# Transformer layers with latent and sparse attention and routed experts

A Trainium2 kernel in Tile, and a series of changes to it. Each change is traced through the code, then its result is given.

The kernel runs a 256-token block through an attention and feed-forward stage and then through layers with latent attention, sparse attention and a mixture of experts. Many matmul operands are split into high and low parts, and TensorE accumulates the products in PSUM tiles of tag `A` (four slots) and tag `H` (two slots). In the routed path, ranking matmuls give each token a slot number, `gather` fills `xg`, and eight expert pairs run `gate_up`, `slot_rows`, `down` and `combine`, which adds into the two `total` tiles on top of the rows of `xp`. Expert weights arrive by DMA into a ring and into the shared SBUF tags `act`, `hl` and `pp`, as `Experts.pump` and `KINDS` direct. Tile derives the semaphores from the accesses to tiles, while `pin` additionally keeps named instructions in program order.

## The kernel

This version passes the check below. Parts that the changes do not touch are left out, as marked.

~~~python
from contextlib import ExitStack
import ml_dtypes
import numpy as np
import concourse.bass as bass
import concourse.tile as tile
from concourse import mybir
from concourse.masks import make_identity
F32 = mybir.dt.float32
F32R = mybir.dt.float32r
BF16 = mybir.dt.bfloat16
I32 = mybir.dt.int32
AF = mybir.ActivationFunctionType
ALU = mybir.AluOpType
AX = mybir.AxisListType
PSUM = bass.MemoryType.PSUM
T = 256
D = 1024
KD = D // 128
DFF = 2816
NF = DFF // 128
WINDOWS = (2, 4, 8, 16)
EPS = 1e-6
NEG = -1e30
ALPHA = 4.0 ** 0.25
RING = 56 * 1024
SPAN = ((0, 128), (128, 256))
def body(tc, a, out, dbg=None, upto=None):
# ... lines 28 to 30 left out
    const = ctx.enter_context(tc.tile_pool(name="const", bufs=1))
    wp = ctx.enter_context(tc.tile_pool(name="wp", bufs=1))
    psum = ctx.enter_context(tc.tile_pool(name="psum", bufs=1, space=PSUM))
    ring = wp.ring(RING, name="ring")
    def A(name, shape=(128, 512)):
        return psum.tile(list(shape), F32, tag="A", name=name, bufs=4)
    def H(name, shape=(128, 2, 512)):
        return psum.tile(list(shape), F32, tag="H", name=name, bufs=2)
    def act(name, dt=F32, shape=(128, KD, T)):
        return wp.tile(list(shape), dt, tag="act", name=name, bufs=10)
    def hl8(name, dt=F32R, shape=(128, 2, 1024)):
        return wp.tile(list(shape), dt, tag="hl", name=name, bufs=5)
    def pp8(name, dt=F32, shape=(128, 2, 1024)):
        return wp.tile(list(shape), dt, tag="pp", name=name, bufs=2)
    def t2(name, shape=(128, 384), dt=F32):
        return wp.tile(list(shape), dt, tag="t2", name=name, bufs=4)
    def t1(name, shape=(128, T), dt=F32):
        return wp.tile(list(shape), dt, tag="t1", name=name, bufs=2)
    def pin(i):
        return tc.keep_in_program_order(i)
    def mm(o, l, r, start, stop):
        return te.matmul(o, lhsT=l, rhs=r, start=start, stop=stop, skip_group_check=True)
    def mm3(o, wh, wl, xh, xl, start, stop):
        mm(o, wh, xh, start, False)
        mm(o, wh, xl, False, False)
        return mm(o, wl, xh, False, stop)
    def transposed(o, x, start):
        te.matmul(o, lhsT=x, rhs=ident, is_transpose=True, start=start, stop=False, skip_group_check=True)
    def lo_of(dst, src, hi, eng=None):
        return (eng or ve).tensor_tensor(out=dst, in0=src, in1=hi.bitcast(F32), op=ALU.subtract)
    def split(raw, shape=(1024,), eng=None, tile_=hl8, scale=1.0):
        t = tile_("hl", F32R, (128, 2, 1024))
        n = int(np.prod(shape))
        hi, lo = (t[:, i, 0:n] for i in range(2))
        if len(shape) == 2:
            hi, lo = (v.rearrange("p (a b) -> p a b", b=shape[1]) for v in (hi, lo))
        if raw is not None:
            se.activation(hi, raw, AF.Copy, scale=scale)
            HI["lo"] = lo_of(lo, raw, hi, eng)
        return hi, lo
    HI = {}
    def keep_warm(n, dst):
        for _ in range(n):
            te.transpose(dst, ident, ident)
    behind = const.tile([128, 3], F32, name="behind")
    def after(i, col):
        ve.tensor_scalar(behind[:, i:i + 1], col, 1.0, 1.0, op0=ALU.max, op1=ALU.min)
    def table(func, col):
        se.activation(warm[:, 1:2], col, func, scale=0.0, bias=epsc[0:1, 0:1])
    epsc = const.tile([128, 2], F32, name="epsc")
    ve.memset(epsc[:, 0:1], EPS)
    ve.memset(epsc[:, 1:2], 1e-5 / ALPHA ** 2)
    warm = const.tile([1, 8], F32, name="warm")
    ident = const.tile([128, 128], F32, name="ident")
    make_identity(nc, ident)
    identb = const.tile([128, 128], BF16, name="identb")
    ge.tensor_copy(identb, ident)
    idg = const.tile([128, 192], F32R, name="idg")
# ... lines 89 to 95 left out
    W = {}
    def load(name, src, shape):
        t = ring.tile(list(shape), F32, name=name)
        sy.dma_start(t, src)
        W[name] = t
    rows = t2("rows", (128, 4, 128))
    VO, n_row = {}, [0, 0, 0, 0]
    def add_rows(key, src, b, r):
        ge.dma_start(rows[n_row[b]:n_row[b] + r, b], src.rearrange("(r c) -> r c", c=128))
        VO[key] = (b, n_row[b])
        n_row[b] += r
# ... lines 107 to 119 left out
    for c in range(4):
        for u in range(4):
            if c == u == 0:
                t = W["in00"] = ring.tile([128, 2, 1024], F32, name="in00")
# ... lines 124 to 141 left out
    vg = const.tile([128, 8], F32, name="vg")
# ... lines 143 to 148 left out
    def pre(seq, i, ahead=2, scale=1.0):
        for name, j in seq[pre.done:i + ahead + 1]:
            HI[name, j] = split(W[name][:, j], scale=scale)
        pre.done = max(pre.done, min(i + ahead + 1, len(seq)))
# ... lines 153 to 180 left out
    vec = const.tile([128, 86], F32, name="vec")
# ... lines 182 to 190 left out
    CV = VO["conv_b"][1], v0[3]
# ... lines 192 to 198 left out
    def cload(name, shape, src, dt=F32, eng=None):
        t = const.tile(list(shape), dt, name=name)
        (eng or ge).dma_start(t, src)
        return t
# ... lines 203 to 222 left out
    rw = const.tile([128, (KD + 1) * 16], F32, name="rw")
# ... lines 224 to 227 left out
    st = const.tile([128, 2, 4], F32, name="st")
    rstd1 = const.tile([128, 2], F32, name="rstd1")
# ... lines 230 to 249 left out
    def tm_evac(c, acc):
        for tt in range(2):
            for h in range(2):
                d = qk[:, tt, h * 512:h * 512 + 512] if c == 0 else (vt, ut)[h][:, tt]
                se.activation(d, acc[tt][h], AF.Copy, scale=rstd1[:, tt:tt + 1])
# ... lines 255 to 271 left out
    QT, KT = qkT[:, 0:4], qkT[:, 4:8]
    att = act("att", F32R)
    att_h, att_l = att[:, 0:4], att[:, 4:8]
    rr = const.tile([128, 2, 16], F32, name="rr")
    sm = const.tile([128, 4, 4, 4], F32, name="sm")
    def qk_norm():
# ... lines 278 to 283 left out
        for tt in range(2):
            z = qk[:, tt].rearrange("p (h d) -> p h d", d=64)
            ve.tensor_tensor(out=z, in0=z, in1=rr[:, tt, :, None].to_broadcast([128, 16, 64]), op=ALU.mult)
            for i in range(2):
                ge.tensor_tensor(out=z[:, 8 * i:8 * i + 8], in0=z[:, 8 * i:8 * i + 8],
                                 in1=qkg[:, i, None, :].to_broadcast([128, 8, 64]), op=ALU.mult)
            tmp = t2("rot", (128, 4, 16, 8))
            x1, x2 = z[:, :, 0:8], z[:, :, 8:16]
            co, si = (cs1[:, tt, i, None, :].to_broadcast([128, 16, 8]) for i in range(2))
            ve.tensor_tensor(out=tmp[:, 0], in0=x1, in1=co, op=ALU.mult)
            ve.tensor_tensor(out=tmp[:, 1], in0=x2, in1=si, op=ALU.mult)
            ve.tensor_tensor(out=tmp[:, 2], in0=x2, in1=co, op=ALU.mult)
            ve.tensor_tensor(out=tmp[:, 3], in0=x1, in1=si, op=ALU.mult)
            ve.tensor_tensor(out=x1, in0=tmp[:, 0], in1=tmp[:, 1], op=ALU.subtract)
            ve.tensor_tensor(out=x2, in0=tmp[:, 2], in1=tmp[:, 3], op=ALU.add)
    def qk_transposes():
        for i, dst in enumerate((QT, KT)):
            pt = H("pt", (128, 4, T))
            for tt in range(2):
                for j in range(4):
                    c0 = i * 512 + j * 128
                    te.transpose(pt[:, j, tt * 128:(tt + 1) * 128], qk[:, tt, c0:c0 + 128], ident)
            se.activation(dst, pt, AF.Copy)
    def pair_of(t):
        return t[:, 0], t[:, 1]
    def softmax_heads(S, n_, scale, nscale, values, hi, lo):
        m = sm[:, n_ % 4].rearrange("p f (h t) -> p f h t", t=2)
        P, PT = (v[:, 0:768].rearrange("p (h c) -> p h c", h=2) for v in pair_of(pp8("P")))
        for tt, (c, n) in enumerate(SPAN):
            most = ve.tensor_reduce(out=m[:, 0, :, tt], in_=S[:, :, c:c + n], axis=AX.X, op=ALU.max)
        if isinstance(scale, float):
            ve.tensor_scalar(m[:, 1], m[:, 0], nscale, None, op0=ALU.mult)
        else:
            ve.tensor_tensor(out=m[:, 1], in0=m[:, 0], in1=nscale[:, None, :].to_broadcast([128, 2, 2]), op=ALU.mult)
        for tt, (c, n) in enumerate(SPAN):
            for i in range(2):
                se.activation(P[:, i, c:c + n], S[:, i, c:c + n], AF.Exp,
                              scale=scale if isinstance(scale, float) else scale[:, tt:tt + 1],
                              bias=m[:, 1, i, tt:tt + 1], accum_out=m[:, 2, i, tt:tt + 1])
        ve.reciprocal(m[:, 3], m[:, 2])
        for tt, (c, n) in enumerate(SPAN):
            done = ve.tensor_tensor(out=P[:, :, c:c + n], in0=P[:, :, c:c + n],
                                    in1=m[:, 3, :, tt:tt + 1].to_broadcast([128, 2, n]), op=ALU.mult)
        for i in range(2):
            for b in range(3):
                te.transpose(S[:, i, 128 * b:128 * b + 128], P[:, i, 128 * b:128 * b + 128], ident)
        for i in range(2):
            if i == 0:
                se.activation(PT[:, i], S[:, i, 0:384], AF.Copy)
            else:
                ve.tensor_copy(PT[:, i], S[:, i, 0:384])
        o = S[:, :, 384:512]
        for i in range(2):
            mm(o[64 * i:64 * i + 64, 0], values(0, i), PT[:, i, 0:128], True, True)
        for i in range(2):
            mm(o[64 * i:64 * i + 64, 1], values(0, i), PT[:, i, 128:256], True, False)
        for i in range(2):
            mm(o[64 * i:64 * i + 64, 1], values(1, i), PT[:, i, 256:384], False, True)
        hi, lo = (v.rearrange("p (t c) -> p t c", t=2) for v in (hi, lo))
        se.activation(hi, o, AF.Copy)
        lo_of(lo, o, hi)
        return done, most
    def causal(S):
        for i in range(2):
            for c in (0, 256):
                mm(S[:, i, c:c + 128], identb, at.maskb[:, c:c + 128], False, True)
    def attn1_scores(j):
        S = H("sc")
        for i in range(2):
            r = slice(64 * i, 64 * i + 64)
            mm(S[:, i, 0:128], QT[r, j, 0:128], KT[r, j, 0:128], True, False)
        for i in range(2):
            r = slice(64 * i, 64 * i + 64)
# ... lines 357 to 360 left out
    def pool_mix():
        pm = act("pm", F32R)
        pmx[0] = pm[:, 0:4], pm[:, 4:8]
        for gg in range(2):
            pp = H("pool")
            for b in range(2):
                g = 2 * gg + b
                o, o2 = pp[:, b, 0:T], pp[:, b, T:2 * T]
                u0, u1 = (ut[:, s, g * 128:(g + 1) * 128] for s in range(2))
                mm(o[:, 0:144], u0, band[:, g, 0:144], True, False)
                mm(o[:, 128:256], u1, band[:, g, 144:272], False, True)
                ps = t2("ps", (128, T))
                se.activation(ps, o, AF.Copy)
# ... lines 374 to 400 left out
    def rowbb():
        return at.rowb[:, None, :].to_broadcast([128, 2, T])
    gates = [None, None]
    def gate_evac(c):
        def f(b, ps):
            g = gates[c][:, 2 * b:2 * b + 2]
            ve.tensor_tensor(out=g, in0=ps, in1=rowbb(), op=ALU.mult)
            for i in range(2):
                j = 2 * b + i
                se.activation(gates[c][:, j], gates[c][:, j], AF.Sigmoid, bias=V("b_gate", 8 * c + j))
        return f
    mix = [None, None]
    def pool_evac(b, ps):
        ve.tensor_tensor(out=gates[1][:, 2 * b:2 * b + 2], in0=ps, in1=gates[1][:, 2 * b:2 * b + 2], op=ALU.mult)
# ... lines 415 to 449 left out
    def heads1():
        for j in range(4):
            S = attn1_scores(j)
            softmax_heads(S, j, 0.125, -0.125, lambda s, i: vt[:, s, (2 * j + i) * 64:(2 * j + i) * 64 + 64],
                          att_h[:, j], att_l[:, j])
# ... lines 455 to 465 left out
    UP = {}
    def up_split(i, ss=(0, 1)):
        c, o = divmod(i, 2)
        for s in ss:
            UP[i, s] = split(W[f"up{c}{s}"][:, :, o * 128:o * 128 + 128], (KD, 128))
# ... lines 471 to 476 left out
    def row_of(cols):
        pr = A("prow", (128, T))
        for tt in range(2):
            te.transpose(pr[:, tt * 128:(tt + 1) * 128], cols[:, tt:tt + 1].to_broadcast([128, 128]), ident)
        ve.tensor_copy(at.rowb, pr)
# ... lines 482 to 499 left out
    DN, ACTV = {}, {}
    def down_split(k):
        c, o = divmod(k, 2)
        with tc.issue_after(last[0].ins), tc.issue_after(last[1].ins):
            DN[k] = split(W[f"down{c}"][:, o], tile_=act)
    UB = [None]
# ... lines 506 to 535 left out
    def down(k, js=range(8)):
        wh, wl = DN[k]
        ac = ACTV[k]
        for j in js:
            o = yT[j // 2][:, j % 2]
            s = slice(j * 128, (j + 1) * 128)
            mm(o, wh[:, s], ac[:, 0], k == 0 and j % 2 == 0, False)
            mm(o, wh[:, s], ac[:, 1], False, False)
            mm(o, wl[:, s], ac[:, 0], False, k == NF - 1)
# ... lines 545 to 568 left out
    ovf = const.tile([128, 2], F32, name="ovf")
    flag = const.tile([1, 1], I32, name="flag")
    m8 = const.tile([128, 2, 8], F32, name="m8")
    R = const.tile([128, 11, 32], F32, name="R")
    selb = const.tile([128, 2, 16], BF16, name="selb")
    gcol = const.tile([128, 8], F32, name="gcol")
    rn = const.tile([128, 4, 4], F32, name="rn")
    def layer_loads(l, again=False):
        def cols(n, c0, c1):
            load(f"{n}{l}", a["w_in_2"][l, :, c0:c1].rearrange("(k p) f -> p k f", p=128), (128, KD, c1 - c0))
        t = W[f"wi{l}"] = ring.tile([128, KD, 296], F32, name=f"wi{l}")
# ... lines 580 to 591 left out
    KINDS = "rraaaaaarrrrrpphhhhh" + "a" + "rrrraaaaaarrrpphhhhh" * 4
    class Experts:
        def __init__(self, l):
            self.l, self.n, self.final = l, 0, []
            self.todo = [(p, m, h, e) for p in range(8) for m in range(3) for h in range(2) for e in range(2)]
            self.todo[2:10] = self.todo[4:10] + self.todo[2:4]
        def pump(self, n):
            while self.n < min(n, len(self.todo)):
                p, m, h, e = self.todo[self.n]
                shape = [128, 4, 512] if m < 2 else [128, 2, D]
                kind = KINDS[self.n]
                name = f"e{self.l}{p}{m}{h}{e}"
                if p == m == 0:
                    self.n += 2
                    for b in range(2):
                        for e in range(2):
                            t = ring.tile([128, 2, 512], F32, name=name)
                            c0 = 512 * h + 256 * b
                            sy.dma_start(t, a["w_gate_2"][self.l, e, c0:c0 + 256].rearrange("(k p) f -> p k f", p=128))
                            for k in range(2):
                                W[f"e{self.l}00{h}{e}", 2 * b + k] = t[:, k]
                    continue
                if kind == "r":
                    t = ring.tile(shape, F32, name=name)
                else:
                    t = dict(a=act, h=hl8, p=pp8)[kind](name, F32, shape)
                src = a[("w_gate_2", "w_up_2", "w_down_2")[m]][self.l, 2 * p + e]
                src = src.rearrange("(k p) f -> p k f" if m < 2 else "(p k) f -> p k f", p=128)[:, shape[1] * h:shape[1] * (h + 1)]
                if p < 6:
                    sy.dma_start(t, src)
                elif p == 7 and m == 2:
                    self.final.append((t, src))
                    if len(self.final) == 4:
                        for c in (slice(0, 768), slice(768, D)):
                            for t_, s_ in self.final:
                                sy.dma_start(t_[:, :, c], s_[:, :, c])
                elif e:
                    for i in range(2):
                        s = slice(i * shape[1] // 2, (i + 1) * shape[1] // 2)
                        for t_, s_ in (self.last, (t, src)):
                            sy.dma_start(t_[:, s], s_[:, s])
                self.last = t, src
                for k in range(shape[1]):
                    W[name, k] = t[:, k]
                self.n += 1
# ... lines 637 to 647 left out
    def some_stats(parts, s6=None, i=0):
        if s6 is None:
            s6 = const.tile([128, 3, 6], F32, name="s6", tag="s6", bufs=2)
        for j, part in enumerate(parts):
            pin(ve.bn_stats(s6[:, i + j], part))
        return s6
    def layer_norm_stats(parts, s6=None):
        n = 3 if s6 else len(parts)
        s6 = s6 or some_stats(parts)
        mv = const.tile([128, 5], F32, name="mv", tag="mv", bufs=2)
# ... lines 658 to 661 left out
    def normalise(dst, src, mv, eng):
        if eng is se:
            ve.scalar_tensor_tensor(out=mv[:, 4:5], in0=mv[:, 0:1], scalar=-1.0, in1=mv[:, 3:4], op0=ALU.mult, op1=ALU.mult)
            se.activation(dst, src, AF.Identity, scale=mv[:, 3:4], bias=mv[:, 4:5])
        else:
            ve.tensor_scalar(dst, src, mv[:, 0:1], mv[:, 3:4], op0=ALU.subtract, op1=ALU.mult)
    def layer(l, xT, xh, xl, general=False):
        ex = Experts(l)
        def wcol(c, n):
            for g, c0, c1 in (("wa", 0, 672), ("wb", 672, 1184), ("wd", 1184, 1312), ("wi", 1312, 1608)):
                if c < c1:
                    return W[f"{g}{l}"][:, :, c - c0:c - c0 + n]
        iq2, ik2 = act("iq2", F32R, (128, 2, 2, T)), t2("ik2", (128, 2, T), F32R)
        SQ = act("SQ")
# ... lines 676 to 694 left out
        WS, PS = {}, {}
# ... lines 696 to 702 left out
        def proj(i, ahead=1):
            for q in range(ahead + 1):
                prep(i + q)
            if i not in PS:
                both = (0, 1) if i == 0 else (i,)
                for q in both:
                    PS[q] = A("prj", (128, T))
                for k in range(KD):
                    for q in both:
                        wh, wl = WS[q]
                        PS["last"] = mm3(PS[q], wh[:, k], wl[:, k], xh[:, k], xl[:, k], k == 0, k == KD - 1)
            n, j, _ = tiles[i]
            ps = PS[i]
            if n == "iq":
                se.activation(iq2[:, j, 0], ps, AF.Copy)
                lo_of(iq2[:, j, 1], ps, iq2[:, j, 0])
            elif n == "ikdk":
                for k2, p in ((ik2, ps[0:64]), (dk2, ps[64:128])):
                    for r in (slice(0, 64), slice(64, 128)):
                        se.activation(k2[r, 0], p, AF.Copy)
                        lo_of(k2[r, 1], p, k2[r, 0])
            elif n == "dq":
                se.activation(dq2[:, j, 0], ps, AF.Copy)
                lo_of(dq2[:, j, 1], ps, dq2[:, j, 0])
            elif n in dest:
                se.activation(dest[n](j), ps, AF.Copy)
            else:
                o = j + (3 if n == "kva" else 0)
                g = V(f"qn{l}" if n == "qa" else f"kvn{l}", j)
                se.activation(nh[:, o], ps, AF.Copy, scale=g)
                ve.scalar_tensor_tensor(out=nl[:, o], in0=ps, scalar=g, in1=nh[:, o].bitcast(F32), op0=ALU.mult, op1=ALU.subtract)
                se.activation(SQ[:, o], ps, AF.Square)
                if j == 1:
                    ge.tensor_tensor(out=SQ[:, o], in0=SQ[:, o], in1=SQ[:, o - 1], op=ALU.add)
# ... lines 737 to 749 left out
        IS = {}
        def index_scores(g):
# ... lines 752 to 757 left out
            S = IS[g]
# ... lines 759 to 761 left out
            for b, h in enumerate(hs):
                for tt, (c, n) in enumerate(SPAN):
                    ve.scalar_tensor_tensor(out=score[:, c:c + n], in0=rl[:, b, c:c + n], scalar=at.dvw[:, tt, 96 + h:97 + h],
                                            in1=(score if h else at.maskb)[:, c:c + n], op0=ALU.mult, op1=ALU.add)
        def key_rope():
            r = slice(64, 128)
            pk = A("pkr", (128, 2, T))
            kt = [t1(f"ktmp{i}")[r] for i in range(2)]
            for i in range(2):
                mm(pk[r, i], at.rep[0:32, i], tmx[0:32, :], i == 0, True)
            for i in range(2):
                ve.tensor_tensor(out=kt[i], in0=pk[r, i], in1=at.krot[r, i], op=ALU.mult)
            ve.tensor_tensor(out=kt[0], in0=kt[0], in1=kt[1], op=ALU.add)
            for i in range(2):
                se.activation(kx[r, 4 * i:4 * i + 4], kt[0][:, None, :].to_broadcast([64, 4, T]), AF.Copy)
        selm = t2("selm", (128, 384), BF16)
        def best_keys():
            for r in range(8):
                for tt, (c, n) in enumerate(SPAN):
                    ve.max(out=m8[:, tt], in_=score[:, c:c + n])
                    ve.match_replace(out=score[:, c:c + n], in_to_replace=m8[:, tt], in_values=score[:, c:c + n], imm_value=-3e38)
            ve.tensor_scalar(score, score, -2e38, NEG, op0=ALU.is_gt, op1=ALU.mult)
            ve.tensor_tensor(out=selm, in0=score, in1=at.maskb, op=ALU.add)
        def latent_stats():
            ps = A("ssq", (128, 4))
            for i, (o, n) in enumerate(((0, 3), (3, 2))):
                for tt in range(2):
                    for k in range(1, n):
                        mm(ps[:, 2 * i + tt:2 * i + tt + 1], SQ[:, o + k, tt * 128:(tt + 1) * 128], one, k == 1, k == n - 1)
            se.activation(rn[:, 0, 0:2], ps[:, 0:2], AF.Sqrt, scale=1.0 / 384, bias=epsc[:, 0:1])
            se.activation(rn[:, 0, 2:4], ps[:, 2:4], AF.Sqrt, scale=1.0 / 256, bias=epsc[:, 0:1])
            table(AF.Exp, rn[0:1, 0, 2:3])
            ve.reciprocal(rn[:, 1], rn[:, 0])
            ve.tensor_scalar(rn[:, 2, 0:2], rn[:, 1, 0:2], 96 ** -0.5, None, op0=ALU.mult)
            ve.tensor_scalar(rn[:, 2, 2:4], rn[:, 1, 2:4], 1 / ALPHA, None, op0=ALU.mult)
            ve.tensor_scalar(rn[:, 3], rn[:, 1], -(96 ** -0.5), None, op0=ALU.mult)
        def key_row():
            pr = A("prk", (128, T))
            for tt in range(2):
                te.transpose(pr[:, tt * 128:(tt + 1) * 128], rn[:, 1, 2 + tt:3 + tt].to_broadcast([128, 128]), ident)
            ve.tensor_copy(at.rowb, pr)
        def keys():
            ukh, ukl = split(W[f"uk{l}"].rearrange("p k f -> p (k f)"))
            pk = [A("knp", (128, 2, T)) for _ in range(2)]
            for jj in range(2):
                for i in range(2):
                    for k in range(2):
                        c = k * 512 + (2 * jj + i) * 128
                        mm3(pk[jj][:, i], ukh[:, c:c + 128], ukl[:, c:c + 128], nh[:, 3 + k], nl[:, 3 + k], k == 0, k == 1)
            key_row()
            for jj in range(2):
                for i in range(2):
                    ve.tensor_tensor(out=kx[0:64, 4 * jj + i:4 * jj + 4:2], in0=pk[jj][64 * i:64 * i + 64],
                                     in1=at.rowb[0:64, None, :].to_broadcast([64, 2, T]), op=ALU.mult)
        def values_():
            uvh, uvl = split(W[f"uv{l}"].rearrange("p k f -> p (k f)"))
            for tt in range(2):
                ps = A("vps")
                for k in range(2):
                    c = slice(k * 512, k * 512 + 512)
                    t_ = slice(tt * 128, tt * 128 + 128)
                    mm(ps, nh[:, 3 + k, t_], uvh[:, c], k == 0, False)
                    mm(ps, nh[:, 3 + k, t_], uvl[:, c], False, False)
                    mm(ps, nl[:, 3 + k, t_], uvh[:, c], False, k == 1)
                se.activation(vm[:, tt], ps, AF.Copy, scale=rn[:, 2, 2 + tt:3 + tt])
        def queries(g):
            qu = W[f"qu{l}"].rearrange("p k (h c) -> p k h c", c=96)[:, :, 2 * g:2 * g + 2]
            hi, lo = (v.rearrange("p (k h) c -> p k h c", h=2) for v in split(None, (6, 128)))
            for d, c in ((slice(0, 96), slice(0, 96)), (slice(96, 128), slice(64, 96))):
                se.activation(hi[:, :, :, d], qu[:, :, :, c], AF.Copy)
                lo_of(lo[:, :, :, d], qu[:, :, :, c], hi[:, :, :, d])
            ps = A("qp", (128, 2, T))
            for i in range(2):
                for k in range(3):
                    mm3(ps[:, i], hi[:, k, i], lo[:, k, i], nh[:, k], nl[:, k], k == 0, k == 2)
            ve.tensor_tensor(out=qx[:, 2 * g:2 * g + 2], in0=ps, in1=at.qrot[:, None, :].to_broadcast([128, 2, T]), op=ALU.mult)
        def mla_scores(j):
            S = H("sc")
            for tt, (c, n) in enumerate(SPAN):
                for i in range(2):
                    h = 2 * j + i
                    mm(S[:, i, c:c + n], qx[:, h, tt * 128:tt * 128 + 128], kx[:, h, 0:n], tt == 0, False)
            causal(S)
            return S
        def mla_pair(j, S):
            return softmax_heads(S, j, rn[:, 2], rn[:, 3, 0:2], lambda s, i: vm[:, s, (2 * j + i) * 64:(2 * j + i) * 64 + 64],
                                 oh[:, j], ol[:, j])
        def dsa_pair(j):
            S = H("sc")
            score_terms([(S[:, i], slice(64 * i, 64 * i + 64)) for i in range(2)], dq2[:, j], dk2)
            for i in range(2):
                mm(S[:, i, 0:384], slopeI[:, 2 * j + i], at.dist, False, False)
            for i in range(2):
                mm(S[:, i, 0:384], identb, selm, False, True)
            softmax_heads(S, j, 0.125, -0.125, lambda s, i: at.dvw[:, s, 32:96], oh[:, 4 + j], ol[:, 4 + j])
        for i in range(4):
            proj(i)
        if not l:
            table(AF.Sqrt, tmx[0:1, 0:1])
        for i in range(4, 9):
            proj(i)
            if i < 8:
                index_scores(i - 4)
            if i == 5:
                key_rope()
                ge.dma_start(slopes, a["c_slope"])
        proj(9)
        proj(10, 0)
        latent_stats()
        keys()
        qx = act("qx")
        oh, ol = act("oh", F32R), act("ol", F32R)
        queries(0)
        S = mla_scores(0)
        queries(1)
        values_()
        first, most = mla_pair(0, S)
        queries(2)
        S = mla_scores(1)
        queries(3)
        mla_pair(1, S)
        for j in (2, 3):
            mla_pair(j, mla_scores(j))
        with tc.issue_after(most.ins):
            best_keys()
        for i in range(11, 13):
            proj(i)
        if not general:
            ex.pump(12)
        acc = [[A(f"wo{tt}{c}") for c in range(2)] for tt in range(2)]
        WO = {}
        def wo_prep(k):
            if k < 8 and k not in WO:
                with tc.issue_after(first.ins):
                    WO[k] = split(W[f"wo{l}{k // 2}"][:, k % 2])
        def wo_mm(k, tts):
            wh, wl = WO[k]
            for tt in tts:
                xh_, xl_ = (z[:, k, tt * 128:tt * 128 + 128] for z in (oh, ol))
                for c in range(2):
                    s = slice(c * 512, c * 512 + 512)
# ... lines 903 to 918 left out
        for tt in range(2):
            for k in (5, 6, 7):
                wo_mm(k, (tt,))
        if not general:
            ex.pump(20)
        z = act("z", shape=(128, 2, KD, 128))
        zh, zl = act("zh", F32R, (128, 2, KD, 128)), act("zl", F32R, (128, 2, KD, 128))
        for tt in range(2):
            mv = layer_norm_stats(acc[tt])
            for c in range(2):
                normalise(z[:, tt, 4 * c:4 * c + 4], acc[tt][c].rearrange("t (k p) -> t k p", p=128), mv, (se, ve)[c])
        xp = act("xp")
        def affine(dst, src, k, eng):
            g, b = V(f"ln1g{l}", k), V(f"ln1b{l}", k)
            if eng is se:
                se.activation(dst, src, AF.Identity, scale=g, bias=b)
            else:
                ve.tensor_scalar(dst, src, g, b, op0=ALU.mult, op1=ALU.add)
        transpose_rows(lambda k, tt: z[:, tt, k], lambda k, ps: affine(xp[:, k], ps, k, (se, ve)[k // 4]), False)
        se.activation(warm[:, 0:1], xp[0:1, 3, 0:1], AF.Sigmoid)
        if dbg is not None and upto == f"xp{l}":
            sy.dma_start(dbg, xp)
            return None
        def residual(sums, tts=range(2)):
            for tt in tts:
                for k in (7, 3, 6, 2, 5, 1, 4, 0):
                    transposed(sums[tt][:, k // 4, 128 * (k % 4):128 * (k % 4) + 128], xp[:, k, tt * 128:tt * 128 + 128], k % 4 == 3)
        part = A("part", (128, T))
        for b in range(2):
            for g in range(4):
                mm(part[32 * g:32 * g + 32], rw[:, 16 * (4 * b + g):16 * (4 * b + g) + 32], xp[:, 4 * b + g], b == 0, b == 1)
        parts = t1("parts", (128, T))
        ve.tensor_copy(parts, part)
        pl = A("pl", (128, 2, 16))
        for tt in range(2):
            mm(pl[:, tt], parts[:, tt * 128:tt * 128 + 128], gsum, True, True)
        def rv(i):
            return R[:, i].rearrange("p (t e) -> p t e", t=2)
        aff, bia, sel, gat, sid = rv(0), rv(1), selb, rv(3), rv(4)
        se.activation(aff, pl, AF.Sigmoid)
        for tt in range(2):
            ge.tensor_copy(zh[:, tt], z[:, tt])
            lo_of(zl[:, tt], z[:, tt], zh[:, tt], ge)
        ve.tensor_tensor(out=bia, in0=aff, in1=rbias[:, None, :].to_broadcast([128, 2, 16]), op=ALU.add)
        b4 = R[:, 1].rearrange("p (g e) -> p g e", e=4)
        cmp = t1("cmp", (128, 2, 8, 4, 4))
        def rank4(out, v, n, c):
            d, o = (cmp[:, i, c:c + n] for i in range(2))
            ve.tensor_tensor(out=d, in0=v[:, :, None, :].to_broadcast([128, n, 4, 4]),
                             in1=v[:, :, :, None].to_broadcast([128, n, 4, 4]), op=ALU.subtract)
            ve.tensor_tensor(out=o.rearrange("p g i j -> p g (i j)"), in0=d.rearrange("p g i j -> p g (i j)"),
                             in1=tri[:, None, :].to_broadcast([128, n, 16]), op=ALU.is_gt)
            ve.tensor_reduce(out=out, in_=o, axis=AX.X, op=ALU.add)
        rank, two = (R[:, i].rearrange("p (g e) -> p g e", e=4) for i in (10, 5))
        rank4(rank, b4, 8, 0)
        ve.scalar_tensor_tensor(out=two, in0=rank, scalar=1.5, in1=b4, op0=ALU.is_lt, op1=ALU.mult)
        q8 = [R[:, 9, 8 * i:8 * i + 8] for i in range(3)]
        ve.tensor_reduce(out=q8[0], in_=two, axis=AX.X, op=ALU.add)
        rank4(q8[1].rearrange("p (t g) -> p t g", t=2), q8[0].rearrange("p (t g) -> p t g", t=2), 2, 0)
        ve.tensor_scalar(q8[2], q8[1], 0.5, None, op0=ALU.is_lt)
        ve.scalar_tensor_tensor(out=sel.rearrange("p t (g e) -> p (t g) e", e=4), in0=rank,
                                scalar=1.5, in1=q8[2][:, :, None].to_broadcast([128, 8, 4]), op0=ALU.is_lt, op1=ALU.mult)
        total = [H(f"sum{tt}") for tt in range(2)]
        residual(total)
        pkb = A("rank", (128, 512))
        pk = pkb[:, 0:32].rearrange("p (t e) -> p t e", t=2)
        keep_warm(16, pkb[:, 128:256])
        U, O1 = upb[:, 0], upb[:, 1]
        mm(pk[:, 0], U, sel[:, 0], True, True)
        mm(pk[:, 1], O1, sel[:, 0], True, False)
        mm(pk[:, 1], U, sel[:, 1], False, True)
        keep_warm(6, pkb[:, 128:256])
        ve.scalar_tensor_tensor(out=sid, in0=pk, scalar=1.0, in1=sel, op0=ALU.add, op1=ALU.mult)
        XG, GS, Y, S6 = {}, {}, {}, {}
        def slots(q):
            G = t2("G", (128, 2, 256), F32R)
            for tt in range(2):
                ve.tensor_tensor(out=G[:, tt].rearrange("p (e s) -> p e s", s=64), in0=iota64[:, None, :].to_broadcast([128, 4, 64]),
                                 in1=sid[:, tt, 4 * q:4 * q + 4, None].to_broadcast([128, 4, 64]), op=ALU.is_equal)
            GS[q] = G
        def gather(q, bs=range(4)):
            G = GS[q]
            if q not in XG:
                XG[q] = act("xg", shape=(128, KD, 256))
            xg = XG[q]
            for b in bs:
                pg = A("pg", (128, 2, 256))
                for tt in range(2):
                    for i in range(2):
                        k = 2 * b + i
                        mm(pg[:, i], zh[:, tt, k], G[:, tt], tt == i == 0, False)
                        mm(pg[:, i], zl[:, tt, k], G[:, tt], False, tt == 1)
                for i in range(2):
                    affine(xg[:, 2 * b + i], pg[:, i], 2 * b + i, (se, ve)[i])
        def gate_up(p, m):
            ps = A("gu")
            xg = XG[p // 2]
            for h in range(2):
                if p == m == 0 and h == 1:
                    gather(0, (2, 3))
                for k in range(4):
                    for e in range(2):
                        c = 128 * (p % 2) + 64 * e
                        mm(ps[64 * e:64 * e + 64], xg[:, 4 * h + k, c:c + 64], W[f"e{l}{p}{m}{h}{e}", k],
                           h == 0 and k == 0, h == 1 and k == 3)
            return ps
        GTs = {}
        def slot_rows(p):
            pt = A("pgt", (128, 288))
            g0, g1 = (GS[p // 2][:, tt, 128 * (p % 2):128 * (p % 2) + 128] for tt in range(2))
            mm(pt[:, 160:288], g1, idg[:, 32:160], True, False)
            mm(pt[:, 0:160], g0, idg[:, 0:160], False, False)
            mm(pt[:, 0:32], g1, idg[:, 160:192], False, True)
            for e in range(2):
                r, x = slice(64 * e, 64 * e + 64), 2 * p + e
                ve.tensor_reduce(out=gcol[r, p:p + 1], in_=pt[r, x:x + 17:16], axis=AX.X, op=ALU.add)
            GTs[p] = t1("GT", (128, T), F32R)
            se.activation(GTs[p], pt[:, 32:288], AF.Copy)
        def combine(p, cs=(0, 1), s=slice(0, 512)):
            GT, y = GTs[p], Y[p]
            for c in cs:
                for i in range(2):
                    for tt in range(2):
                        mm(total[tt][:, c, s], GT[:, tt * 128:tt * 128 + 128], y[:, i, c * 512 + s.start:c * 512 + s.stop], False, p == 7 and i == 1)
        def dense_experts():
            sums = act("sums", shape=(128, 2, 2, 512))
            for tt in range(2):
                se.activation(sums[:, tt], total[tt], AF.Copy)
                total[tt] = sums[:, tt]
            for e in range(16):
                wg = []
                for m, n in enumerate(("w_gate_2", "w_up_2", "w_down_2")):
                    src = a[n][l, e].rearrange("(k p) f -> p k f" if m < 2 else "(p k) f -> p k f", p=128)
                    for h in range(2):
                        r = 4 if m < 2 else 2
                        t = ring.tile([128, r, 512 * 4 // r], F32, name="dw")
                        sy.dma_start(t, src[:, r * h:r * h + r])
                        wg.append(t)
                aT = act("daT", shape=(128, 4, 512))
                for j in range(4):
                    ps = A("dgu", (128, 2, T))
                    for m in range(2):
                        for k in range(KD):
                            mm(ps[:, m], wg[2 * m + k // 4][:, k % 4, j:512:4], xp[:, k], k == 0, k == KD - 1)
                    sg = t2("dsg", (128, T))
                    se.activation(sg, ps[:, 0], AF.Silu)
                    ve.tensor_tensor(out=aT[:, j, 0:T], in0=ps[:, 1], in1=sg, op=ALU.mult)
                for tt in range(2):
                    for c in range(2):
                        s = slice(c * 512, c * 512 + 512)
                        ps = A("ddn")
                        for k in range(4):
                            mm(ps, aT[:, k, tt * 128:tt * 128 + 128], wg[4 + k // 2][:, k % 2, s], k == 0, k == 3)
                        d = sums[:, tt, c]
                        ve.scalar_tensor_tensor(out=d, in0=ps, scalar=gat[:, tt, e:e + 1], in1=d, op0=ALU.mult, op1=ALU.add)
        def gates_():
            ve.scalar_tensor_tensor(out=gat, in0=sid, scalar=0.5, in1=aff, op0=ALU.is_gt, op1=ALU.mult)
            ve.tensor_reduce(out=R[:, 7, 2:4], in_=gat, axis=AX.X, op=ALU.add)
            ve.reciprocal(R[:, 7, 4:6], R[:, 7, 2:4])
            ve.scalar_tensor_tensor(out=gat, in0=gat, scalar=1 / ALPHA, in1=R[:, 7, 4:6, None].to_broadcast([128, 2, 16]), op0=ALU.mult, op1=ALU.mult)
        def routed_experts():
            ex.pump(21)
# ... lines 1081 to 1087 left out
            for tt in range(2):
                mm(count, O1, sel[:, tt], tt == 0, tt == 1)
            ve.tensor_reduce(out=ovf[:, l:l + 1], in_=count, axis=AX.X, op=ALU.max)
            if l == 1:
                ve.tensor_tensor(out=flag, in0=ovf[0:1, 0:1], in1=ovf[0:1, 1:2], op=ALU.max)
            for p in range(8):
                ex.pump(12 * p + 22)
                psg = gate_up(p, 0)
                ex.pump(12 * p + 24)
                sg = t2("sg", (128, 512))
                se.activation(sg, psg, AF.Silu)
                if p == 7:
                    table(AF.Sqrt, sg[0:1, 0:1])
                slot_rows(p)
                psu = gate_up(p, 1)
                ex.pump(12 * p + 28)
                ve.scalar_tensor_tensor(out=sg, in0=psu, scalar=gcol[:, p:p + 1], in1=sg, op0=ALU.mult, op1=ALU.mult)
                if p:
                    combine(p - 1, (0,))
                if p % 2 == 1 and p < 7:
                    slots(p // 2 + 1)
                pt = A("pact", (128, 4, 128))
                for k in range(4):
                    te.transpose(pt[:, k], sg[:, k:512:4], ident)
                aT = t2("aT", (128, 4, 128))
                se.activation(aT, pt, AF.Copy)
                if p:
                    combine(p - 1, (1,))
                pd = [A("pd") for _ in range(2)]
                def down(h, c, s=slice(0, 512), b=None):
                    for k in range(2):
                        for e in range(2):
                            mm(pd[c if b is None else b][64 * e:64 * e + 64, s], aT[:, 2 * h + k, 64 * e:64 * e + 64],
                               W[f"e{l}{p}2{h}{e}", k][:, c * 512 + s.start:c * 512 + s.stop], h == 0 and k == 0, h == 1 and k == 1)
                y = Y[p] = act("y", F32R, (128, 2, D))
                def rows_out(c, s=slice(0, 512), b=None):
                    h_, l_ = (y[:, i, c * 512 + s.start:c * 512 + s.stop] for i in range(2))
                    ps = pd[c if b is None else b][:, s]
                    se.activation(h_, ps, AF.Copy)
                    lo = lo_of(l_, ps, h_)
                    if b is not None:
                        pin(lo)
                if p == 7:
                    for h in range(2):
                        down(h, 0)
                    rows_out(0)
                    s, t = slice(0, 256), slice(256, 512)
                    for h in range(2):
# ... lines 1136 to 1138 left out
                    for tt in range(2):
                        S6[tt] = some_stats([total[tt][:, 0]])
                    rows_out(1, s)
                    pd.append(A("pd"))
# ... lines 1143 to 1146 left out
                    for tt in range(2):
                        some_stats([total[tt][:, 1, s]], S6[tt], 1)
                    combine(7, (1,), t)
                    for tt in range(2):
                        some_stats([total[tt][:, 1, t]], S6[tt], 2)
                    break
                for h in range(2):
# ... lines 1154 to 1202 left out
    keep = ctx.enter_context(tc.tile_pool(name="keep", bufs=1, space=bass.MemoryType.DRAM)).tile([128, KD, T], F32, name="keep")
# ... lines 1204 to 1271 left out
_CONST = constants()
_INS = [
# ... lines 1274 to 1278 left out
def kernel(**inputs):
# ... lines 1280 to 1283 left out
    for name, v in [(n, inputs[n]) for n in _INS] + list(_CONST.items()):
        v = np.ascontiguousarray(v)
        arrays[f"in_{name}_dram"] = v
        args[name] = nc.dram_tensor(f"in_{name}_dram", v.shape, mybir.dt.from_np(v.dtype), kind="ExternalInput").ap()
    out = nc.dram_tensor("out_0_dram", (1, T, D), F32, kind="ExternalOutput").ap()
# ... lines 1289 to 1293 left out
~~~

## The check

Each version is built for the chip and then run in the instruction-level simulator with its race detector on. The run must end, and the outputs must be finite and agree with the reference within bounds. A version can fail by a data race (a PSUM bank conflict among them), a semaphore race, a deadlock, NaN or inf, wrong values, a read of memory that it has not written, or a refusal by the build. The simulator fills memory that was never written with NaN and refuses most reads of bytes that still belong to an earlier tile. Tile gives a tile its slot at its first write; tiles of one tag take their slots in the order in which the code first writes them, while other ready work may be reordered; a deadlock over slots is found when the kernel is built.

## Change 1, to the kernel above

~~~diff
--- before.py
+++ after.py
@@ -55,7 +55,7 @@
         mm(o, wh, xl, False, False)
         return mm(o, wl, xh, False, stop)
     def transposed(o, x, start):
-        te.matmul(o, lhsT=x, rhs=ident, is_transpose=True, start=start, stop=False, skip_group_check=True)
+        return te.matmul(o, lhsT=x, rhs=ident, is_transpose=True, start=start, stop=False, skip_group_check=True)
     def lo_of(dst, src, hi, eng=None):
         return (eng or ve).tensor_tensor(out=dst, in0=src, in1=hi.bitcast(F32), op=ALU.subtract)
     def split(raw, shape=(1024,), eng=None, tile_=hl8, scale=1.0):
@@ -942,7 +942,9 @@
         def residual(sums, tts=range(2)):
             for tt in tts:
                 for k in (7, 3, 6, 2, 5, 1, 4, 0):
-                    transposed(sums[tt][:, k // 4, 128 * (k % 4):128 * (k % 4) + 128], xp[:, k, tt * 128:tt * 128 + 128], k % 4 == 3)
+                    t = transposed(sums[tt][:, k // 4, 128 * (k % 4):128 * (k % 4) + 128], xp[:, k, tt * 128:tt * 128 + 128], k % 4 == 3)
+                    if not general:
+                        pin(t)
         part = A("part", (128, T))
         for b in range(2):
             for g in range(4):
@@ -979,10 +981,11 @@
         ve.scalar_tensor_tensor(out=sel.rearrange("p t (g e) -> p (t g) e", e=4), in0=rank,
                                 scalar=1.5, in1=q8[2][:, :, None].to_broadcast([128, 8, 4]), op0=ALU.is_lt, op1=ALU.mult)
         total = [H(f"sum{tt}") for tt in range(2)]
-        residual(total)
+        if general:
+            residual(total)
         pkb = A("rank", (128, 512))
         pk = pkb[:, 0:32].rearrange("p (t e) -> p t e", t=2)
-        keep_warm(16, pkb[:, 128:256])
+        keep_warm(32, pkb[:, 128:256])
         U, O1 = upb[:, 0], upb[:, 1]
         mm(pk[:, 0], U, sel[:, 0], True, True)
         mm(pk[:, 1], O1, sel[:, 0], True, False)
@@ -1039,7 +1042,7 @@
             for c in cs:
                 for i in range(2):
                     for tt in range(2):
-                        mm(total[tt][:, c, s], GT[:, tt * 128:tt * 128 + 128], y[:, i, c * 512 + s.start:c * 512 + s.stop], False, p == 7 and i == 1)
+                        pin(mm(total[tt][:, c, s], GT[:, tt * 128:tt * 128 + 128], y[:, i, c * 512 + s.start:c * 512 + s.stop], False, p == 7 and i == 1))
         def dense_experts():
             sums = act("sums", shape=(128, 2, 2, 512))
             for tt in range(2):
@@ -1101,18 +1104,22 @@
                 slot_rows(p)
                 psu = gate_up(p, 1)
                 ex.pump(12 * p + 28)
-                ve.scalar_tensor_tensor(out=sg, in0=psu, scalar=gcol[:, p:p + 1], in1=sg, op0=ALU.mult, op1=ALU.mult)
+                pin(ve.scalar_tensor_tensor(out=sg, in0=psu, scalar=gcol[:, p:p + 1], in1=sg, op0=ALU.mult, op1=ALU.mult))
                 if p:
                     combine(p - 1, (0,))
+                else:
+                    residual(total, (0,))
                 if p % 2 == 1 and p < 7:
                     slots(p // 2 + 1)
                 pt = A("pact", (128, 4, 128))
                 for k in range(4):
-                    te.transpose(pt[:, k], sg[:, k:512:4], ident)
+                    pin(te.transpose(pt[:, k], sg[:, k:512:4], ident))
                 aT = t2("aT", (128, 4, 128))
                 se.activation(aT, pt, AF.Copy)
                 if p:
                     combine(p - 1, (1,))
+                else:
+                    residual(total, (1,))
                 pd = [A("pd") for _ in range(2)]
                 def down(h, c, s=slice(0, 512), b=None):
                     for k in range(2):
@@ -1125,8 +1132,7 @@
                     ps = pd[c if b is None else b][:, s]
                     se.activation(h_, ps, AF.Copy)
                     lo = lo_of(l_, ps, h_)
-                    if b is not None:
-                        pin(lo)
+                    pin(lo)
                 if p == 7:
                     for h in range(2):
                         down(h, 0)
~~~

The non-general `residual` transposes move from before the ranking into expert pair 0 of `routed_experts`, more instructions are pinned in program order, and the first `keep_warm` doubles. Two things are to be checked: whether each bank of `total` receives its `residual` transposes before any `combine` matmul, and whether `xg` can get an `act` slot under the pinned order while `xp` awaits its last read.

In trip `p == 0`, `residual(total, (0,))` and `residual(total, (1,))` transpose all eight blocks of `xp` into each tile. The blocks k = 7 and k = 3 pass `start`, one for each bank. `combine(p - 1, (0,))` first runs in trip 1, on the same tiles, with start False. So each bank holds the `xp` rows first.

`act` has ten slots. `KINDS` marks entries 2 to 7 and entry 20 with "a", so pumping to 21 holds seven weight tiles; `zh`, `zl` and `xp` fill the rest. `xg` is the eleventh. The seven weights are read by `gate_up(0, 1)` and by `down`, all of which need `xg`. `zh` and `zl` are still read by `gather(0, (2, 3))`, which writes into `xg`. Only `xp` could leave.

Its last readers are the pinned transposes of `residual(total, (1,))`, printed after `pin(te.transpose(pt[:, k], sg[:, k:512:4], ident))`. The transposes into `pt` need `sg`, `sg` needs `psu`, and `psu` needs `xg`. So `xg` waits for `xp`, `xp` for the pinned order, and that order for `xg`: a deadlock.

Verdict: it deadlocks.

Result: the version deadlocked.

~~~text
DeadlockException: Deadlock detected!
Tile e01201_5317 (needed by I-5318, InstDMACopy from kernel.py::621) is waiting for a slot of tag 'ring_64_79' of pool 'wp' (bufs=1); live tiles on the bytes of that tag's free slots: e00000_4780, e00000_4782.
Tile e01210_5358 (needed by I-5359, InstDMACopy from kernel.py::621) is waiting for a slot of tag 'ring_64_80' of pool 'wp' (bufs=1); live tiles on the bytes of that tag's free slots: e00000_4784, e00000_4786.
Tile xg_5284 (needed by I-5294, InstActivation from kernel.py::934) is waiting for a slot of tag 'act' of pool 'wp' (bufs=10); all of that tag's slots are held by e00100_4788, e00101_4790, e00110_4792, e00111_4794, e00200_4796, e00201_4798, e01200_5279, xp_5167, zh_5145, zl_5146.
[cut]
~~~

## Change 2, to the kernel above

~~~diff
--- before.py
+++ after.py
@@ -979,10 +979,11 @@
         ve.scalar_tensor_tensor(out=sel.rearrange("p t (g e) -> p (t g) e", e=4), in0=rank,
                                 scalar=1.5, in1=q8[2][:, :, None].to_broadcast([128, 8, 4]), op0=ALU.is_lt, op1=ALU.mult)
         total = [H(f"sum{tt}") for tt in range(2)]
-        residual(total)
+        if general:
+            residual(total)
         pkb = A("rank", (128, 512))
         pk = pkb[:, 0:32].rearrange("p (t e) -> p t e", t=2)
-        keep_warm(16, pkb[:, 128:256])
+        keep_warm(32, pkb[:, 128:256])
         U, O1 = upb[:, 0], upb[:, 1]
         mm(pk[:, 0], U, sel[:, 0], True, True)
         mm(pk[:, 1], O1, sel[:, 0], True, False)
@@ -1010,6 +1011,7 @@
                         mm(pg[:, i], zl[:, tt, k], G[:, tt], False, tt == 1)
                 for i in range(2):
                     affine(xg[:, 2 * b + i], pg[:, i], 2 * b + i, (se, ve)[i])
+        GTs = {}
         def gate_up(p, m):
             ps = A("gu")
             xg = XG[p // 2]
@@ -1019,10 +1021,9 @@
                 for k in range(4):
                     for e in range(2):
                         c = 128 * (p % 2) + 64 * e
-                        mm(ps[64 * e:64 * e + 64], xg[:, 4 * h + k, c:c + 64], W[f"e{l}{p}{m}{h}{e}", k],
+                        GTs["last"] = mm(ps[64 * e:64 * e + 64], xg[:, 4 * h + k, c:c + 64], W[f"e{l}{p}{m}{h}{e}", k],
                            h == 0 and k == 0, h == 1 and k == 3)
             return ps
-        GTs = {}
         def slot_rows(p):
             pt = A("pgt", (128, 288))
             g0, g1 = (GS[p // 2][:, tt, 128 * (p % 2):128 * (p % 2) + 128] for tt in range(2))
@@ -1039,7 +1040,7 @@
             for c in cs:
                 for i in range(2):
                     for tt in range(2):
-                        mm(total[tt][:, c, s], GT[:, tt * 128:tt * 128 + 128], y[:, i, c * 512 + s.start:c * 512 + s.stop], False, p == 7 and i == 1)
+                        pin(mm(total[tt][:, c, s], GT[:, tt * 128:tt * 128 + 128], y[:, i, c * 512 + s.start:c * 512 + s.stop], False, p == 7 and i == 1))
         def dense_experts():
             sums = act("sums", shape=(128, 2, 2, 512))
             for tt in range(2):
@@ -1101,14 +1102,14 @@
                 slot_rows(p)
                 psu = gate_up(p, 1)
                 ex.pump(12 * p + 28)
-                ve.scalar_tensor_tensor(out=sg, in0=psu, scalar=gcol[:, p:p + 1], in1=sg, op0=ALU.mult, op1=ALU.mult)
+                pin(ve.scalar_tensor_tensor(out=sg, in0=psu, scalar=gcol[:, p:p + 1], in1=sg, op0=ALU.mult, op1=ALU.mult))
                 if p:
                     combine(p - 1, (0,))
                 if p % 2 == 1 and p < 7:
                     slots(p // 2 + 1)
                 pt = A("pact", (128, 4, 128))
                 for k in range(4):
-                    te.transpose(pt[:, k], sg[:, k:512:4], ident)
+                    pin(te.transpose(pt[:, k], sg[:, k:512:4], ident))
                 aT = t2("aT", (128, 4, 128))
                 se.activation(aT, pt, AF.Copy)
                 if p:
@@ -1125,8 +1126,7 @@
                     ps = pd[c if b is None else b][:, s]
                     se.activation(h_, ps, AF.Copy)
                     lo = lo_of(l_, ps, h_)
-                    if b is not None:
-                        pin(lo)
+                    pin(lo)
                 if p == 7:
                     for h in range(2):
                         down(h, 0)
~~~

The early `residual` call is limited to the general path, `GTs` is defined earlier and records the last `gate_up` matmul, the first `keep_warm` doubles, and more instructions are pinned. Two things are to be checked: whether the pinned instructions can all be scheduled with the slots they need, and whether both `total` tiles hold the `xp` rows before `combine` accumulates into them on the routed path.

Per trip the pinned order is the `scalar_tensor_tensor` on `psu`, `combine(p - 1, (0,))`, four transposes of `sg`, `combine(p - 1, (1,))`, and the `lo_of` calls in `rows_out`. `sg` gives `pt`, `pt` gives `aT`, `aT` gives `pd`, and `pd` gives the `y` that the next trip's `combine` reads, so each draws on earlier ones only. On the routed path `xp` is now last read by the `part` matmuls; seven weight tiles, `zh` and `zl` leave `xg` the tenth `act` slot. `GTs["last"]` displaces no integer key. The order can be scheduled.

`residual` is the call whose transposes open the banks of `total`, with `start` at k = 7 and k = 3. The diff puts it under `if general:` and gives the routed path nothing in exchange. In trip 1, `combine(0, (0,))` begins at c = i = tt = 0 and passes start False.

That matmul adds to what stands in `total[0]`, so it reads a tile without a write, in a slot whose bytes belong to an earlier `H` tile. The simulator refuses the read. A chip would lose the `xp` rows as well.

Verdict: it reads memory that it has not written, or goes out of bounds.

Result: the version read memory that it had not written, or went out of bounds.

~~~text
RuntimeError: Attempt to read data for psum tensor sum0_5234 (id: 106) accessed memory that's potentially conflicting with
  - pt_5168 (line 38, 
~~~

## Change 3, to the kernel above

~~~diff
--- before.py
+++ after.py
@@ -1009,7 +1009,7 @@
                         mm(pg[:, i], zh[:, tt, k], G[:, tt], tt == i == 0, False)
                         mm(pg[:, i], zl[:, tt, k], G[:, tt], False, tt == 1)
                 for i in range(2):
-                    affine(xg[:, 2 * b + i], pg[:, i], 2 * b + i, (se, ve)[i])
+                    affine(xg[:, 2 * b + i], pg[:, i], 2 * b + i, (se, ve)[b % 2])
         def gate_up(p, m):
             ps = A("gu")
             xg = XG[p // 2]
@@ -1104,6 +1104,8 @@
                 ve.scalar_tensor_tensor(out=sg, in0=psu, scalar=gcol[:, p:p + 1], in1=sg, op0=ALU.mult, op1=ALU.mult)
                 if p:
                     combine(p - 1, (0,))
+                else:
+                    residual(total, (1,))
                 if p % 2 == 1 and p < 7:
                     slots(p // 2 + 1)
                 pt = A("pact", (128, 4, 128))
~~~

The evacuation engine in `gather` is chosen by the parity of `b`, and expert pair 0 issues a `residual` into `total[1]` besides the earlier one. Two things are to be checked: whether `total[1]` holds the `xp` rows exactly once when `combine` first adds to it, and whether `xg` can get its `act` slot with `xp` read by the later `residual`.

`residual(total)` fills both tiles before the ranking, and trip `p == 0` runs `residual(total, (1,))` again. Its order is k = 7, 3, 6, 2, 5, 1, 4, 0, with `start` at `k % 4 == 3`. So k = 7 opens bank 1 and k = 3 opens bank 0. The Trainium skill, page "PSUM — Partial Sum Buffer", states that such a matmul clears the written-bits of the whole bank in the quadrants it writes. The six later blocks find clear bits and overwrite. The second pass replaces the rows and does not double them. `combine(0, (0,))` comes in trip 1, on the same tile, so `total[1]` holds `xp` once.

At `xg`, `act` holds seven weight tiles, `zh`, `zl` and `xp`: ten of ten. The added transposes are not pinned. They read `xp` and `ident` and write `total[1]`, which already has its `H` slot, so they need nothing from `xg` or `sg` and can run as ready work. `xp` then leaves and `xg` takes its slot.

`(se, ve)[b % 2]` changes only the engine: both branches of `affine` compute scale times source plus bias.

Verdict: it passes the check.

Result: the version passed the check.

## Change 4, to the kernel above

~~~diff
--- before.py
+++ after.py
@@ -1039,7 +1039,7 @@
             for c in cs:
                 for i in range(2):
                     for tt in range(2):
-                        mm(total[tt][:, c, s], GT[:, tt * 128:tt * 128 + 128], y[:, i, c * 512 + s.start:c * 512 + s.stop], False, p == 7 and i == 1)
+                        pin(mm(total[tt][:, c, s], GT[:, tt * 128:tt * 128 + 128], y[:, i, c * 512 + s.start:c * 512 + s.stop], False, p == 7 and i == 1))
         def dense_experts():
             sums = act("sums", shape=(128, 2, 2, 512))
             for tt in range(2):
@@ -1101,7 +1101,7 @@
                 slot_rows(p)
                 psu = gate_up(p, 1)
                 ex.pump(12 * p + 28)
-                ve.scalar_tensor_tensor(out=sg, in0=psu, scalar=gcol[:, p:p + 1], in1=sg, op0=ALU.mult, op1=ALU.mult)
+                pin(ve.scalar_tensor_tensor(out=sg, in0=psu, scalar=gcol[:, p:p + 1], in1=sg, op0=ALU.mult, op1=ALU.mult))
                 if p:
                     combine(p - 1, (0,))
                 if p % 2 == 1 and p < 7:
~~~

The `combine` matmuls and the `scalar_tensor_tensor` that forms `sg` from `psu` are now pinned in program order. Two things are to be checked: whether the pinned instructions can be scheduled in that order with the `A`, `t2` and `act` slots their inputs need, and whether the unpinned `residual` transposes into each `total` bank still precede the `combine` matmuls there.

In trip `p` the pinned order is the `scalar_tensor_tensor`, four matmuls of `combine(p - 1, (0,))` and four of `combine(p - 1, (1,))`. The first reads `psu`, `gcol` and `sg`, made above it by `gate_up(p, 1)`, `slot_rows(p)` and the Silu. The matmuls read `GTs[p - 1]` and `Y[p - 1]` from the trip before, and that `y` hangs on that trip's own `scalar_tensor_tensor` through `pt`, `aT` and `pd`. No input comes from a later pinned instruction.

Of the four `A` slots, `psg` returns at the Silu, the `pgt` tile after its two reductions and Copy, and `psu` at the pinned instruction itself. `sg` leaves its `t2` slot at the unpinned transposes into `pt`. In `act`, `residual(total)` reads `xp` before the expert loop, so seven weight tiles, `zh` and `zl` leave `xg` the tenth slot. The order can be scheduled.

`residual(total)` is printed before the first `combine`, and both write the same tiles, so Tile keeps them in that order. Blocks k = 7 and k = 3 open the two banks with `start`; `combine` passes False and adds to the `xp` rows.

Verdict: it passes the check.

Result: the version passed the check.

## Change 5, on top of change 4

~~~diff
--- before.py
+++ after.py
@@ -1108,7 +1108,7 @@
                     slots(p // 2 + 1)
                 pt = A("pact", (128, 4, 128))
                 for k in range(4):
-                    te.transpose(pt[:, k], sg[:, k:512:4], ident)
+                    pin(te.transpose(pt[:, k], sg[:, k:512:4], ident))
                 aT = t2("aT", (128, 4, 128))
                 se.activation(aT, pt, AF.Copy)
                 if p:
@@ -1125,8 +1125,7 @@
                     ps = pd[c if b is None else b][:, s]
                     se.activation(h_, ps, AF.Copy)
                     lo = lo_of(l_, ps, h_)
-                    if b is not None:
-                        pin(lo)
+                    pin(lo)
                 if p == 7:
                     for h in range(2):
                         down(h, 0)
~~~

The transposes of `sg` into `pt` and every `lo_of` in `rows_out`, formerly only those with `b` given, are now pinned in program order. Two things are to be checked: whether `pt` can get its `A` slot when its pinned transposes come due, and whether each pinned `lo_of` can have its `pd` and `y` ready without waiting on a later pinned instruction.

`pt` is the `A` tile after `psg`, the `pgt` tile and `psu` in its trip, and the tag has four slots. `psg` is released by the Silu, the `pgt` tile by the reductions into `gcol` and the Copy into `GTs[p]`, and `psu` by the `scalar_tensor_tensor` that the version it starts from already pins ahead of these transposes. All these readers stand above `pin(te.transpose(pt[:, k], sg[:, k:512:4], ident))`, so none waits for it and `pt` gets a slot.

A `lo_of` in `rows_out` reads `pd` and the high half of `y`. `pd` comes from the unpinned `down` matmuls on `aT`, which is the Copy of this trip's `pt`. For `y` in trip 0, `act` holds seven weight tiles, `zh`, `zl` and `xg`. `gate_up(0, 1)` releases four and `down` two, `ex.pump(12 * p + 28)` and `ex.pump(12 * p + 32)` take six back for entries 25 to 30, and `y` gets the slot of `xg` after the unpinned `gate_up(1, 1)`, its last reader. `Y[p - 1]` is released by `combine(p - 1, (1,))`, pinned above this trip's `lo_of`.

So the chain runs `sg`, `pt`, `pd`, `y`, then next trip's `combine`, always forward in the pinned order.

Verdict: it passes the check.

Result: the version passed the check.

## Change 6, on top of change 5

~~~diff
--- before.py
+++ after.py
@@ -978,16 +978,13 @@
         ve.tensor_scalar(q8[2], q8[1], 0.5, None, op0=ALU.is_lt)
         ve.scalar_tensor_tensor(out=sel.rearrange("p t (g e) -> p (t g) e", e=4), in0=rank,
                                 scalar=1.5, in1=q8[2][:, :, None].to_broadcast([128, 8, 4]), op0=ALU.is_lt, op1=ALU.mult)
-        total = [H(f"sum{tt}") for tt in range(2)]
-        residual(total)
-        pkb = A("rank", (128, 512))
-        pk = pkb[:, 0:32].rearrange("p (t e) -> p t e", t=2)
-        keep_warm(16, pkb[:, 128:256])
+        pk = A("rank", (128, 2, 16))
         U, O1 = upb[:, 0], upb[:, 1]
         mm(pk[:, 0], U, sel[:, 0], True, True)
         mm(pk[:, 1], O1, sel[:, 0], True, False)
         mm(pk[:, 1], U, sel[:, 1], False, True)
-        keep_warm(6, pkb[:, 128:256])
+        total = [H(f"sum{tt}") for tt in range(2)]
+        residual(total, range(2 if general else 1))
         ve.scalar_tensor_tensor(out=sid, in0=pk, scalar=1.0, in1=sel, op0=ALU.add, op1=ALU.mult)
         XG, GS, Y, S6 = {}, {}, {}, {}
         def slots(q):
~~~

The ranking tile shrinks to `[128, 2, 16]`, both `keep_warm` calls go, and `residual` follows the ranking matmuls, covering only `total[0]` unless `general` is set. Two things are to be checked: whether the ranking matmuls into `pk` still give `sid` the right sums, and whether every `total` tile holds its `xp` rows before `combine` accumulates into it.

`pk` takes 32 fp32 columns of one bank. `mm(pk[:, 0], U, sel[:, 0], True, True)` completes the first half. The next matmul opens `pk[:, 1]` with start True, and the third adds `U` with `sel[:, 1]` to it with start False. The Trainium skill, page "PSUM — Partial Sum Buffer", states that an opening matmul clears written-bits, not data, so `pk[:, 0]` keeps its sums. The dropped `keep_warm` transposes wrote only `pkb[:, 128:256]`, which `sid` never used. `sid` is right.

On the routed path `residual(total, range(2 if general else 1))` runs with tt = 0 alone. It opens both banks of `total[0]`; `total[1]` gets no transposes from it, and the diff adds no other call. The version it starts from filled both tiles here.

In trip 1, `combine(0, (0,))` loops tt innermost. At tt = 0 it adds to the filled `total[0]`. The next matmul, tt = 1, passes start False into `total[1][:, 0]`. It adds to bytes that belong to an earlier `H` tile, and the simulator refuses that read. A chip would lack the `xp` terms of the second 128 tokens.

Verdict: it reads memory that it has not written, or goes out of bounds.

Result: the version read memory that it had not written, or went out of bounds.

~~~text
RuntimeError: Attempt to read data for psum tensor sum1_5239 (id: 108) accessed memory that's potentially conflicting with
  - pt_5169 (line 38, 
~~~

## Change 7, to the kernel above

~~~diff
--- before.py
+++ after.py
@@ -310,7 +310,7 @@
         m = sm[:, n_ % 4].rearrange("p f (h t) -> p f h t", t=2)
         P, PT = (v[:, 0:768].rearrange("p (h c) -> p h c", h=2) for v in pair_of(pp8("P")))
         for tt, (c, n) in enumerate(SPAN):
-            most = ve.tensor_reduce(out=m[:, 0, :, tt], in_=S[:, :, c:c + n], axis=AX.X, op=ALU.max)
+            ve.tensor_reduce(out=m[:, 0, :, tt], in_=S[:, :, c:c + n], axis=AX.X, op=ALU.max)
         if isinstance(scale, float):
             ve.tensor_scalar(m[:, 1], m[:, 0], nscale, None, op0=ALU.mult)
         else:
@@ -342,7 +342,7 @@
         hi, lo = (v.rearrange("p (t c) -> p t c", t=2) for v in (hi, lo))
         se.activation(hi, o, AF.Copy)
         lo_of(lo, o, hi)
-        return done, most
+        return done
     def causal(S):
         for i in range(2):
             for c in (0, 256):
@@ -768,12 +768,10 @@
             pk = A("pkr", (128, 2, T))
             kt = [t1(f"ktmp{i}")[r] for i in range(2)]
             for i in range(2):
-                mm(pk[r, i], at.rep[0:32, i], tmx[0:32, :], i == 0, True)
-            for i in range(2):
+                mm(pk[r, i], at.rep[0:32, i], tmx[0:32, :], True, True)
                 ve.tensor_tensor(out=kt[i], in0=pk[r, i], in1=at.krot[r, i], op=ALU.mult)
-            ve.tensor_tensor(out=kt[0], in0=kt[0], in1=kt[1], op=ALU.add)
-            for i in range(2):
-                se.activation(kx[r, 4 * i:4 * i + 4], kt[0][:, None, :].to_broadcast([64, 4, T]), AF.Copy)
+            ge.tensor_tensor(out=kx[r], in0=kt[0][:, None, :].to_broadcast([64, 8, T]),
+                             in1=kt[1][:, None, :].to_broadcast([64, 8, T]), op=ALU.add)
         selm = t2("selm", (128, 384), BF16)
         def best_keys():
             for r in range(8):
@@ -802,16 +800,16 @@
             ve.tensor_copy(at.rowb, pr)
         def keys():
             ukh, ukl = split(W[f"uk{l}"].rearrange("p k f -> p (k f)"))
-            pk = [A("knp", (128, 2, T)) for _ in range(2)]
             for jj in range(2):
+                ps = A("knp", (128, 2, T))
                 for i in range(2):
                     for k in range(2):
                         c = k * 512 + (2 * jj + i) * 128
-                        mm3(pk[jj][:, i], ukh[:, c:c + 128], ukl[:, c:c + 128], nh[:, 3 + k], nl[:, 3 + k], k == 0, k == 1)
-            key_row()
-            for jj in range(2):
+                        mm3(ps[:, i], ukh[:, c:c + 128], ukl[:, c:c + 128], nh[:, 3 + k], nl[:, 3 + k], k == 0, k == 1)
+                if jj == 0:
+                    key_row()
                 for i in range(2):
-                    ve.tensor_tensor(out=kx[0:64, 4 * jj + i:4 * jj + 4:2], in0=pk[jj][64 * i:64 * i + 64],
+                    ve.tensor_tensor(out=kx[0:64, 4 * jj + i:4 * jj + 4:2], in0=ps[64 * i:64 * i + 64],
                                      in1=at.rowb[0:64, None, :].to_broadcast([64, 2, T]), op=ALU.mult)
         def values_():
             uvh, uvl = split(W[f"uv{l}"].rearrange("p k f -> p (k f)"))
@@ -835,15 +833,13 @@
                 for k in range(3):
                     mm3(ps[:, i], hi[:, k, i], lo[:, k, i], nh[:, k], nl[:, k], k == 0, k == 2)
             ve.tensor_tensor(out=qx[:, 2 * g:2 * g + 2], in0=ps, in1=at.qrot[:, None, :].to_broadcast([128, 2, T]), op=ALU.mult)
-        def mla_scores(j):
+        def mla_pair(j):
             S = H("sc")
             for tt, (c, n) in enumerate(SPAN):
                 for i in range(2):
                     h = 2 * j + i
                     mm(S[:, i, c:c + n], qx[:, h, tt * 128:tt * 128 + 128], kx[:, h, 0:n], tt == 0, False)
             causal(S)
-            return S
-        def mla_pair(j, S):
             return softmax_heads(S, j, rn[:, 2], rn[:, 3, 0:2], lambda s, i: vm[:, s, (2 * j + i) * 64:(2 * j + i) * 64 + 64],
                                  oh[:, j], ol[:, j])
         def dsa_pair(j):
@@ -870,20 +866,14 @@
         latent_stats()
         keys()
         qx = act("qx")
-        oh, ol = act("oh", F32R), act("ol", F32R)
         queries(0)
-        S = mla_scores(0)
         queries(1)
         values_()
-        first, most = mla_pair(0, S)
         queries(2)
-        S = mla_scores(1)
         queries(3)
-        mla_pair(1, S)
-        for j in (2, 3):
-            mla_pair(j, mla_scores(j))
-        with tc.issue_after(most.ins):
-            best_keys()
+        oh, ol = act("oh", F32R), act("ol", F32R)
+        first = [mla_pair(j) for j in range(4)][0]
+        best_keys()
         for i in range(11, 13):
             proj(i)
         if not general:
@@ -978,16 +968,13 @@
         ve.tensor_scalar(q8[2], q8[1], 0.5, None, op0=ALU.is_lt)
         ve.scalar_tensor_tensor(out=sel.rearrange("p t (g e) -> p (t g) e", e=4), in0=rank,
                                 scalar=1.5, in1=q8[2][:, :, None].to_broadcast([128, 8, 4]), op0=ALU.is_lt, op1=ALU.mult)
-        total = [H(f"sum{tt}") for tt in range(2)]
-        residual(total)
-        pkb = A("rank", (128, 512))
-        pk = pkb[:, 0:32].rearrange("p (t e) -> p t e", t=2)
-        keep_warm(16, pkb[:, 128:256])
+        pk = A("rank", (128, 2, 16))
         U, O1 = upb[:, 0], upb[:, 1]
         mm(pk[:, 0], U, sel[:, 0], True, True)
         mm(pk[:, 1], O1, sel[:, 0], True, False)
         mm(pk[:, 1], U, sel[:, 1], False, True)
-        keep_warm(6, pkb[:, 128:256])
+        total = [H(f"sum{tt}") for tt in range(2)]
+        residual(total, range(2 if general else 1))
         ve.scalar_tensor_tensor(out=sid, in0=pk, scalar=1.0, in1=sel, op0=ALU.add, op1=ALU.mult)
         XG, GS, Y, S6 = {}, {}, {}, {}
         def slots(q):
@@ -1039,7 +1026,7 @@
             for c in cs:
                 for i in range(2):
                     for tt in range(2):
-                        mm(total[tt][:, c, s], GT[:, tt * 128:tt * 128 + 128], y[:, i, c * 512 + s.start:c * 512 + s.stop], False, p == 7 and i == 1)
+                        pin(mm(total[tt][:, c, s], GT[:, tt * 128:tt * 128 + 128], y[:, i, c * 512 + s.start:c * 512 + s.stop], False, p == 7 and i == 1))
         def dense_experts():
             sums = act("sums", shape=(128, 2, 2, 512))
             for tt in range(2):
@@ -1104,6 +1091,8 @@
                 ve.scalar_tensor_tensor(out=sg, in0=psu, scalar=gcol[:, p:p + 1], in1=sg, op0=ALU.mult, op1=ALU.mult)
                 if p:
                     combine(p - 1, (0,))
+                else:
+                    residual(total, (1,))
                 if p % 2 == 1 and p < 7:
                     slots(p // 2 + 1)
                 pt = A("pact", (128, 4, 128))
~~~

The change reworks `key_rope` and `keys`, merges `mla_scores` into `mla_pair`, reorders attention, drops `keep_warm` around the ranking, pins `combine`, and moves the non-general `residual` of `total[1]` into expert pair 0. Two things are to be checked: whether `kx` is completely and correctly written before the score matmuls, and whether `xg` can get an `act` slot with `xp` read by the later `residual`.

In `key_rope` both products lie in the single bank of `pk`. Opening i = 1 with start True clears written-bits and leaves the finished data of i = 0. VectorE forms `kt[0]` and `kt[1]` in SBUF, so the GpSimd add touches no PSUM, and it writes `kx[r]`: rows 64 to 127 of eight heads. In `keys`, each `jj` has its own `ps`, and `key_row()` fills `at.rowb` before the first multiply. The slices `4 * jj + i:4 * jj + 4:2` give heads 0, 2, 1, 3, then 4, 6, 5, 7, rows 0 to 63. `mla_pair` reads `kx` afterwards, so all of it is written.

At `xg`, `act` holds seven weight tiles, `zh`, `zl` and `xp`, ten of ten. `residual(total, (1,))` is unpinned. It needs `xp`, `ident` and an `H` slot; `total[0]` holds one of the two, the other is for `total[1]`. It waits on neither `xg` nor `sg`, so it runs as ready work, `xp` leaves, and `xg` enters.

The pinned `combine` first runs in trip 1, after both tiles were opened by k = 7 and k = 3.

Verdict: it passes the check.

Result: the version passed the check.
